# A change to a kernel

A Trainium2 kernel in raw Bass. Each change is traced through the code before it is run; then its result is given, and at the end why.

## The inputs

From the reference program:

~~~python
D_MODEL = 1024
BATCH = 1
SEQ = 256
DEPTH = 1
DEC_BATCH = 8
DEC_SEQ = 8
PAST_LEN = 2048
PAGE_SIZE = 128
D_MIX = D_MODEL
D_CONV = D_MIX // 2
D_HGRN = D_MIX - D_CONV
CONV_WIDTH = 3
CONV_GROUPS = 8
HGRN_EXPAND = 128
HGRN_HEADS = D_HGRN // HGRN_EXPAND
DK = HGRN_EXPAND
DV = D_HGRN // HGRN_HEADS
CHUNK = 64
N_EXPERTS = 32
TOP_K = 4
D_FF = D_MODEL
SWIGLU_LIMIT = 7.0
SWIGLU_ALPHA = 1.702
EPS = 1e-6
D_PROJ = 3 * D_CONV + 4 * D_HGRN
kernel_name = "hybrid_shortconv_hgrn2_moe_step"
_drawn_inputs = setup_inputs
def setup_inputs(seed: int = 0) -> dict:
    key = jax.random.key(seed)
    ks = jax.random.split(key, 24)
    nrm = lambda k, s, sc: jax.random.normal(k, s, jnp.float32) * sc
    return {
        "x_prompt": nrm(ks[0], (BATCH, SEQ, D_MODEL), 1.0),
        "x_sample": nrm(ks[1], (DEC_BATCH, DEC_SEQ, D_MODEL), 1.0),
        "state_conv": nrm(ks[2], (DEPTH, DEC_BATCH, CONV_WIDTH - 1, D_CONV), 1.0),
        "state_hgrn": nrm(ks[3], (DEPTH, DEC_BATCH, HGRN_HEADS, DK, DV), 0.3),
        "lb_logits": nrm(ks[4], (DEPTH + 1, D_HGRN), 0.5),
        "norm_mix_w": 1.0 + nrm(ks[5], (DEPTH, D_MODEL), 0.02),
        "w_in": nrm(ks[6], (DEPTH, D_MODEL, D_PROJ), D_MODEL ** -0.5),
        "conv_w": nrm(ks[7], (DEPTH, CONV_WIDTH, D_CONV), CONV_WIDTH ** -0.5),
        "conv_b": nrm(ks[8], (DEPTH, D_CONV), 0.01),
        "gnorm_w": 1.0 + nrm(ks[9], (DEPTH, D_HGRN), 0.02),
        "w_out": nrm(ks[10], (DEPTH, D_MIX, D_MODEL), D_MIX ** -0.5),
        "norm_ffn_w": 1.0 + nrm(ks[11], (DEPTH, D_MODEL), 0.02),
        "router_w": nrm(ks[12], (DEPTH, D_MODEL, N_EXPERTS), D_MODEL ** -0.5),
        "router_b": nrm(ks[13], (DEPTH, N_EXPERTS), 0.01),
        "w_gate": nrm(ks[14], (DEPTH, N_EXPERTS, D_MODEL, D_FF), D_MODEL ** -0.5),
        "b_gate": nrm(ks[15], (DEPTH, N_EXPERTS, D_FF), 0.01),
        "w_up": nrm(ks[16], (DEPTH, N_EXPERTS, D_MODEL, D_FF), D_MODEL ** -0.5),
        "b_up": nrm(ks[17], (DEPTH, N_EXPERTS, D_FF), 0.01),
        "w_down": nrm(ks[18], (DEPTH, N_EXPERTS, D_FF, D_MODEL), D_FF ** -0.5),
        "b_down": nrm(ks[19], (DEPTH, N_EXPERTS, D_MODEL), 0.01),
        "final_norm_w": 1.0 + nrm(ks[20], (D_MODEL,), 0.02),
    }
def setup_inputs(seed=0):
    import zlib
    import numpy as np
    out = dict(_drawn_inputs(seed))
    spreads = {}
    factors = {'b_gate': 8.0, 'b_up': 22.028, 'b_down': 8.0, 'final_norm_w': 8.622}
    for name, (base, spread) in spreads.items():
        noise = np.random.default_rng([zlib.crc32(name.encode()), seed]).standard_normal(out[name].shape)
        drawn = base * np.exp(spread * noise) if base else spread * noise
        out[name] = __import__('jax').numpy.asarray(drawn.astype(out[name].dtype))
    for name, factor in factors.items():
        out[name] = (out[name] * factor).astype(out[name].dtype)
    return out
~~~

## The kernel

This version passes the check below. Parts that the changes do not touch are left out, as marked.

~~~python
import concourse.bass as bass
from concourse import mybir
from contextlib import ExitStack
def hybrid_shortconv_hgrn2_moe_step(nc, A):
    f32, bf16, u8 = mybir.dt.float32, mybir.dt.bfloat16, mybir.dt.uint8
    i32, u32 = mybir.dt.int32, mybir.dt.uint32
    ALU, ACT, AX = mybir.AluOpType, mybir.ActivationFunctionType, mybir.AxisListType
    D = 1024
    KT = D // 128
    NP, NSEQ, LS = 256, 8, 8
    NT = NP + NSEQ * LS
    TOK = [(0, 128), (128, 128), (256, 64)]
    NH = 4
    E = 32
# ... lines 15 to 19 left out
    LIMIT, ALPHA, EPS = 7.0, 1.702, 1e-6
    NLEV = 7
    NR = 16
    W_CHUNK = {"f": (2, 8), "q": (4, 6), "i": (6, 10), "g": (8, 12), "cg": (10, 2), "vc": (12, 4), "bg": (14, 0)}
    L_S0, L_BIAS, L_WOUT, L_EXP = 0, 18, 20, 24
    LPE = 12
    PER_BODY = 4
    BODIES = E // PER_BODY
# ... lines 28 to 33 stand in the diff
    UNITS = ([("f", h) for h in range(NH)] + [("q", h) for h in range(NH)]
             + [("i", c, b) for c in range(2) for b in range(2)] + [("i", 0, 2)] + [("g", h) for h in range(NH)]
             + [("cg", c) for c in range(NH)] + [("vc", c) for c in range(NH)] + [("bg", c) for c in range(NH)])
    UIDX = {u: n for n, u in enumerate(UNITS)}
    UNITS_OF = [(len(UNITS) + 1) // 2, len(UNITS) // 2]
# ... lines 39 to 50 left out
    LAST = [0, 6, 3]
# ... lines 52 to 56 left out
    with ctx:
# ... lines 58 to 92 left out
        maskIn = view(R3, 3584, "p (l t) -> p l t", shape=(NLEV, 128), l=NLEV)
        h2f = view(R3, 0, "p (b d) -> p b d", shape=(2, D), b=2)
        kTok = view(R3, 1280, "p (n d) -> p n d", shape=(10, 128), n=10)
        stP = view(R3, 0, "p (h d) -> p h d", shape=(4, 128), h=4)
        tailT = view(R3, 4096, shape=(512,))
# ... lines 98 to 103 stand in the diff
        u = view(R4, 1280, "p (c t) -> p c t", shape=(4, NT + 2 + 2 * NSEQ), c=4)
        junk = view(R4, 0, shape=(D,))
        bias3 = R4[:, 0:1536].bitcast(bf16).rearrange("p (m d) -> p m d", m=3)
        oh = view(R4, 1536, "p (b k e) -> p b k e", shape=(3, TOPK, E), b=3, k=TOPK)
        PT = R4[:, 1920:1920 + NT].bitcast(bf16).rearrange("p (n t) -> p n t", n=2)
        consts = sb("consts", [128, 128 * 4 + 34 + 8 + 8 + 32])
        ident, tri, ones, iota2 = [consts[:, 128 * n:128 * n + 128] for n in range(4)]
# ... lines 111 to 145 left out
        ps = ctx.enter_context(nc.psum_tensor("ps", [128, 8, 512], f32))
# ... lines 147 to 158 left out
        wUsed = sem("w_used")
        xgMM, gtMM, xgTMM, hidTMM, scatMM = sem("xg_mm"), sem("gt_mm"), sem("xgT_mm"), sem("hidT_mm"), sem("scat_mm")
# ... lines 161 to 166 left out
        sigDone, xgOut, gtOut, hidTOut = sem("sig_done"), sem("xg_out"), sem("gt_out"), sem("hidT_out")
# ... lines 168 to 175 left out
        prep, gatesDone, aDone, uDone, tDone = sem("prep"), sem("gates_done"), sem("a_done"), sem("u_done"), sem("t_done")
        hidDone, xgTOut, accDone = sem("hid_done"), sem("xgT_out"), sem("acc_done")
        posShift, zeroed, moeDone, finDone, normed = sem("pos_shift"), sem("zeroed"), sem("moe_done"), sem("fin_done"), sem("normed")
        lastMM = sem("last_mm")
        yHigh, yRest, yMid, yLow = sem("y_high"), sem("y_rest"), sem("y_mid"), sem("y_low")
# ... lines 181 to 186 left out
        vSelDone, s0Scaled, tailIn, biasDone, biasPart, biasRest, ehDone = (sem("vsel_done"), sem("s0_scaled"), sem("tail_in"),
# ... lines 188 to 200 left out
            return v[:, :, 1, :] if len(ap.shape) == 2 else v[:, :, :, 1, :]
        START = 1
        def bank(h):
            return 2 + 2 * (h % 2) + h // 2
# ... lines 205 to 210 stand in the diff
            rounds = count_of_rounds(eng) if rounds is None else rounds
            with eng.If(rounds > 1):
                close_round(0)
                with eng.Fori(1, ROUNDS) as r:
# ... lines 215 to 225 left out
        def _(sp):
# ... lines 227 to 234 left out
            def load_in(L, col):
                sp.dma_start(slot_k(L, 256), w_in[:, :, 256 * col:256 * col + 256]).then_inc(ringIn[L % NR], 16)
            for b, (t0, n) in enumerate(TOK[:2]):
                sp.dma_start(xb[b], A["x_prompt"][0, t0:t0 + n, :]).then_inc(xIn[b], 16)
            sp.dma_start(ident, A["consts"][:, 0:128]).then_inc(identIn, 16)
# ... lines 240 to 258 left out
            for i in range(MPB):
                L = L_EXP + 4 * i
                s, e, m = L % NR, i // 3, i % 3
                if i < 4:
# ... lines 263 to 272 left out
                    sp.sem_inc(lateIn[s // 4], 16)
                elif i == FIRST:
                    for n, arrived in enumerate((ringIn[s], startIn[0], lateIn[s // 4], startIn[1])):
                        sp.wait_ge(wUsed, n + 1 + START)
                        load_quarter(e, m, s, n, arrived)
                else:
                    sp.wait_ge(wUsed, 4 * (i - 4) + 2 + START)
                    load_half(e, m, s, 0, ringIn[s])
                    sp.wait_ge(wUsed, 4 * (i - 4) + 4 + START)
                    load_half(e, m, s, 1, lateIn[s // 4])
            sp.sem_inc(endIn, 16)
# ... lines 284 to 289 stand in the diff
                        load_half(e, m, s, 0, ringIn[s])
                        if ends and i == MPB - 1:
                            sp.wait_ge(wUsed, used(3))
                            load_quarter(e, m, s, 2, lateIn[s // 4])
                            sp.wait_ge(wUsed, used(4))
                            load_quarter(e, m, s, 3, endIn)
                        else:
                            sp.wait_ge(wUsed, used(4))
                            load_half(e, m, s, 1, lateIn[s // 4])
                    else:
                        sp.wait_ge(wUsed, used(4))
                        load_matrix(e, m, s)
                        sp.sem_inc(lateIn[s // 4], 16)
                    if i == FIRST:
                        for arrived in startIn:
                            sp.sem_inc(arrived, 16)
                if not ends:
                    sp.sem_inc(endIn, 16)
            with sp.Fori(1, BODIES - FINE) as it:
                body(0, it)
            for n in range(BODIES - FINE, BODIES):
                body(0, n, halves=True, ends=n == BODIES - 1)
            sp.wait_ge(roundsDone, 1)
            def all_loads(r):
                with sp.Fori(0, BODIES) as it:
                    body(r * (LPE * E), it)
# ... lines 316 to 329 left out
        def _(pool):
            credit(pool, ehDone)
# ... lines 332 to 355 left out
            def pick(value, par):
                pool.sem_inc(aloneP, 1)
                pool.tensor_copy(eh[:, par, :], expCol[:, value].broadcast_to([128, SLOTS])).then_inc(ehDone, 1)
            pool.wait_ge(tailIn, 1)
            def one_round(r):
# ... lines 361 to 370 stand in the diff
        @block.scalar
        def _(act):
            credit(act, sigDone, xgOut, gtOut, hidTOut, yHigh, yMid)
            act.dma_start(parRows[:], A["par_rows"]).then_inc(parIn, 16)
# ... lines 375 to 377 left out
            for b in range(3):
# ... lines 379 to 388 left out
                act.activation(st[:, 3 + b:4 + b], total, ACT.Sqrt, bias=epsT[:], scale=1.0 / D).then_inc(rootDone, 1)
# ... lines 390 to 392 left out
            for item in SCHED:
# ... lines 394 to 399 left out
                if kind == "f":
                    h = item[1]
                    act.activation(fdec[:, h, :], src, ACT.Sigmoid)
                    act.activation(kS[:, h, :], src, ACT.Sigmoid, scale=-1.0).then_inc(out, 1)
                elif kind == "q":
                    act.activation(q[:, item[1], :], src, ACT.Copy).then_inc(out, 1)
                elif kind == "i":
                    _, c, b = item
                    act.wait_ge(maskOut, 1)
                    if b < 2:
                        act.activation(v[:, b, 256 * c:256 * c + 256], ps[:, n % 2, 0:256], ACT.Copy).then_inc(out, 1)
                    else:
                        act.activation(v[:, 2, 0:256], ps[:, n % 2, 0:256], ACT.Copy).then_inc(out, 1)
                elif kind == "g":
                    act.activation(g[:, item[1], :], src, ACT.Sigmoid).then_inc(gSig, 1)
                elif kind == "cg":
                    act.activation(cv[:, item[1], :], src, ACT.Copy).then_inc(out, 1)
                elif kind == "cross":
                    act.wait_ge(levMM, 2 * (NLEV + 1) + 1)
                    act.activation(sc[:, :, 256:384], ps[:, 6, :].rearrange("p (h t) -> p h t", h=4), ACT.Copy)\
                       .then_inc(crossOut, 1)
                elif kind == "o":
                    h = item[1]
                    act.wait_ge(oMM, h + 1)
                    act.activation(sc[:, h, 0:NT], ps[:, bank(h), 0:NT], ACT.Square).then_inc(oSq, 1)
                elif kind == "ss":
                    h = item[1]
                    act.wait_ge(ssMM, h + 1)
                    act.activation(sc[:, h, 0:NT], ps[:, 6 + h % 2, 0:NT], ACT.Sqrt, bias=epsT[:], scale=1.0 / 128).then_inc(oRoot, 1)
                elif kind == "ktok":
                    act.wait_ge(kTokMM, 1)
                    act.wait_ge(mixDone, NH)
                    act.activation(kTok[:, 0:8, :].rearrange("p n d -> p (n d)"), ps[:, 6:8, :].rearrange("p a n -> p (a n)"),
                                   ACT.Copy)
                    act.activation(kTok[:, 8:10, :].rearrange("p n d -> p (n d)"), ps[:, 2, 0:256], ACT.Copy).then_inc(kTokOut, 1)
                elif kind == "stp":
                    act.wait_ge(stPMM, 1)
                    act.activation(stP.rearrange("p h d -> p (h d)"), ps[:, 6, :], ACT.Copy).then_inc(stPOut, 1)
# ... lines 438 to 442 left out
            act.activation(b3, biasRaw[:, 0:3 * D], ACT.Copy).then_inc(biasPart, 1)
            act.wait_ge(biasRest, 1)
            act.activation(b3[64:128], biasRaw[64:128, 0:3 * D], ACT.Copy).then_inc(biasPart, 1)
            act.wait_ge(biasRest, 2)
            act.activation(b3[96:128], biasRaw[96:128, 0:3 * D], ACT.Copy).then_inc(biasDone, 1)
            act.wait_ge(stOut, 16)
            def keep_turned():
                act.wait_ge(x2TMM, 2)
                act.wait_ge(lgPartMM, 1)
                act.activation(x2T.rearrange("p k t -> p (k t)"), ps[:, 6:8, :].rearrange("p a n -> p (a n)"), ACT.Copy)\
                    .then_inc(x2TOut, 1)
            def keep_parts(b):
# ... lines 455 to 457 left out
                act.activation(lgPart, ps[:, 1, 0:128], ACT.Copy).then_inc(lgPartOut, 1)
# ... lines 459 to 463 left out
            def root2(b):
# ... lines 465 to 470 left out
                act.activation(st[:, 12 + b:13 + b], total, ACT.Sqrt, bias=epsT[:], scale=1.0 / D).then_inc(root2Done, 1)
            def part(b, p):
                act.wait_ge(resid if p else normed, b + 1)
                act.activation(h2p[:, p, b, 0:WIDE[b]], h2f[:, b % 2, 0:WIDE[b]], ACT.Copy).then_inc(partDone, 1)
# ... lines 475 to 497 left out
            act.activation(tailT[0:18, :], ps[0:18, 7, :], ACT.Copy).then_inc(tailTOut, 1)
# ... lines 499 to 501 left out
            def one_round(r):
                p0, e0 = r * (E + 1), r * E
                def keep_rows(m):
                    act.wait_ge(xgMM, m + 1 + START)
                    act.wait_ge(xgTMM, m + START)
                    act.activation(xgs, ps[:, 3, :], ACT.Copy).then_inc(xgOut, 1)
                def keep_slots(m, scattered, par):
                    act.wait_ge(gtMM, m + 1 + START)
                    act.wait_ge(scatMM, scattered + START)
                    act.activation(PT[:, par, :], ps[:, 5, 0:NT], ACT.Copy).then_inc(gtOut, 1)
                keep_rows(p0)
                keep_slots(p0, e0 * 3, 0)
                if isinstance(r, int):
# ... lines 515 to 537 stand in the diff
            bring_table(ACT.Sqrt, 3)
            for b in range(3):
                act.wait_ge(moeDone, b + 1)
                if b:
                    act.wait_ge(finSq, b)
# ... lines 543 to 549 left out
                act.activation(st[:, 3 + b:4 + b], total, ACT.Sqrt, bias=epsT[:], scale=1.0 / D).then_inc(finRoot, 1)
        @block.vector
        def _(dve):
# ... lines 553 to 557 left out
            def need(*done):
                for s, n in done:
                    dve.wait_ge(s, n)
            credit(dve, posShift, prep, gatesDone, yRest, yLow, aDone, uDone, tDone, hidDone, xgTOut, accDone)
            TT, TS, STT = dve.tensor_tensor, dve.tensor_scalar, dve.scalar_tensor_tensor
# ... lines 563 to 569 left out
            need(did(TT(fold[:], ident[:, 0:64], ident[:, 64:128], ALU.add), foldOut))
            did(TT(fours[:], fold[:, 0:32], fold[:, 32:64], ALU.add), foldOut)
            def scale_rows(b):
                dve.wait_ge(rootDone, b + 1)
                need(did(dve.reciprocal(st[:, 6 + b:7 + b], st[:, 3 + b:4 + b])))
                TS(xs[b], xb[b], st[:, 6 + b:7 + b], None, ALU.mult).then_inc(scaleDone, 1)
            LB, CW, CB, GN, NM, NF, NG = 0, 8, 20, 24, 28, 36, 44
            def norm_columns(b):
                t0, n = TOK[b]
                dve.wait_ge(xTMM, b + 1)
                if b < 2:
                    TT(hT[:, :, t0:t0 + n], ps[:, 2 + 2 * b:4 + 2 * b, :].rearrange("p a (k t) -> p (a k) t", t=128),
                       par[:, NM:NM + 8].unsqueeze(2).broadcast_to([128, 8, n]), ALU.mult).then_inc(hTOut, 1)
                else:
                    TT(hT[:, :, t0:t0 + n].rearrange("p (h c) t -> p h c t", h=2), ps[:, 6, :].rearrange("p (c h t) -> p h c t", c=4, h=2),
# ... lines 585 to 588 left out
            need(did(TT(lbW[:, 0, :], par[:, LB:LB + 4], par[:, LB + 4:LB + 8], ALU.max)))
            did(TT(lbW[:, 1:3, :], par[:, LB:LB + 8].rearrange("p (a h) -> p a h", a=2),
                   lbW[:, 0, :].unsqueeze(1).broadcast_to([128, 2, 4]), ALU.subtract), parOut)
# ... lines 592 to 601 left out
            need(did(TT(lbW[:, 3, :], lbW[:, 1, :], lbW[:, 2, :], ALU.add)))
            need(did(dve.reciprocal(lbW[:, 4, :], lbW[:, 3, :])))
            need(did(TT(lb[:], lbW[:, 1, :], lbW[:, 4, :], ALU.mult)))
            need(did(TS(oml[:], lb[:], -1.0, 1.0, ALU.mult, ALU.add)))
# ... lines 606 to 608 left out
            did(dve.tensor_copy(identb[:], ident))
# ... lines 610 to 618 left out
            for item in SCHED:
# ... lines 620 to 623 left out
                if kind == "f":
                    h = item[1]
                    dve.wait_ge(unitOut[n % 2], n // 2 + 1)
                    did(TS(fdec[:, h, :], fdec[:, h, :], oml[:, h:h + 1], lb[:, h:h + 1], ALU.mult, ALU.add))
                    kDone[h] = did(TS(kS[:, h, :], kS[:, h, :], oml[:, h:h + 1], None, ALU.mult), kScaled)
                elif kind == "g":
                    h = item[1]
                    dve.wait_ge(gSig, h + 1)
                    gateDone[h] = did(STT(g[:, h, :], src[:, 0:NT], par[:, GN + h:GN + h + 1], g[:, h, :], ALU.mult, ALU.mult), unitOut[n % 2])
# ... lines 633 to 641 left out
                elif kind == "bg":
# ... lines 643 to 649 left out
                    done = did(TS(cs, us[:, :, 0:8], w(0), par[:, CB + c:CB + c + 1], ALU.mult, ALU.add))
                    for j in (1, 2):
                        need(done)
                        did(STT(cp, u[:, c, j:NP + j], w(j), cp, ALU.mult, ALU.add))
                        done = did(STT(cs, us[:, :, j:8 + j], w(j), cs, ALU.mult, ALU.add))
                    dve.wait_ge(projMM, n + 1)
                    need(done)
                    TT(mixT[:, c, :], src[:, 0:NT], cv[:, c, :], ALU.mult).then_inc(unitOut[n % 2], 1)
# ... lines 658 to 694 left out
                elif kind == "ss":
# ... lines 696 to 699 left out
                    TT(mixT[:, NH + h, :], ps[:, bank(h), 0:NT], g[:, h, :], ALU.mult).then_inc(mixDone, 1)
# ... lines 701 to 708 left out
                elif kind == "sts":
# ... lines 710 to 712 left out
                    for half, h in enumerate((p, p + 2)):
                        TT(s0v[:, :, h, :], s0v[:, :, h, :],
                           ps[:, 2 + 2 * half:4 + 2 * half, :].rearrange("p a (b d) -> p (a b) d", d=128), ALU.add).then_inc(stSOut, 1)
# ... lines 716 to 723 left out
            TT(biasRaw[64:128, 0:3 * D], biasRaw[64:128, 0:3 * D], b3[64:128], ALU.subtract).then_inc(biasRest, 1)
            dve.wait_ge(biasPart, 2)
            dve.wait_ge(biasRest, 1)
            TT(biasRaw[96:128, 0:3 * D], biasRaw[96:128, 0:3 * D], b3[96:128], ALU.subtract).then_inc(biasRest, 1)
            WB = [0, 2, 4]
            def add_mixer(b):
                dve.wait_ge(woutMM, b + 1)
                mixed = ps[:, WB[b]:WB[b] + 2, :].rearrange("p a n -> p (a n)") if b < 2 else ps[:, WB[b], :]
                TT(xb[b], xb[b], mixed, ALU.add).then_inc(x2Done, 1)
# ... lines 733 to 740 left out
            def norm_rows(b):
# ... lines 742 to 744 left out
                TS(h2f[:, b % 2, 0:WIDE[b]], xb[b], st[:, 15 + b:16 + b], None, ALU.mult).then_inc(normed, 1)
            def remainder(b, p):
                hf = h2f[:, b % 2, 0:WIDE[b]]
                dve.wait_ge(partDone, 2 * b + 1 + p)
                if p == 0:
                    dve.wait_ge(normed, b + 1)
                    TT(hf, hf, h2p[:, 0, b, 0:WIDE[b]], ALU.subtract).then_inc(resid, 1)
                else:
                    dve.wait_ge(resid, b + 1)
                    TT(h2p[:, 2, b, 0:WIDE[b]], hf, h2p[:, 1, b, 0:WIDE[b]], ALU.subtract).then_inc(h2Parts, 1)
            def choose(b):
                four = [128, TOPK, E]
                dve.wait_ge(lgMM, b + 1)
                need(did(STT(lg[:, b, :], ps[:, LGB[b], E * b:E * b + E], st[:, 15 + b:16 + b], rb[:], ALU.mult, ALU.add)))
                need(did(dve.max(mx[:, b, :], lg[:, b, :])))
                need(did(dve.max_index(mi[:, b, :], mx[:, b, :], lg[:, b, :])))
                need(did(TT(oh[:, b], expId.unsqueeze(1).broadcast_to(four), mi[:, b, 0:4].unsqueeze(2).broadcast_to(four),
                            ALU.is_equal)))
                dve.tensor_reduce(sel[:, b, :], oh[:, b].rearrange("p k e -> p e k"), AX.X, ALU.max).then_inc(selDone, 1)
            def lower(b):
                did(TS(lg[:, b, 0:4], mx[:, b, 0:4], mx[:, b, 0:1], None, ALU.subtract), mxDone)
            def spread(b, col):
                if b < 2:
                    return TS(P[:, b, :], iota2, posm[:, b, col], None, ALU.is_equal)
                return TS(P[:, 2:4, :].rearrange("p n s -> p (n s)"), halfIota[:], posm[:, 2, col], None, ALU.is_equal)
            def place(b):
                dve.wait_ge(posMM, max(b + 1, 2))
                dve.wait_ge(selDone, b + 1)
                need(did(STT(posm[:, b, 0:E], ps[:, 5, 128 + E * b:128 + E * b + E], 1.0, sel[:, b, :], ALU.add, ALU.mult), posOut))
                return spread(b, slice(0, 1))
            def weigh(b0, b1):
# ... lines 776 to 778 left out
                need(did(dve.tensor_reduce(s_, e_, AX.X, ALU.add)))
                need(did(dve.reciprocal(s_, s_)))
                need(did(TT(e_, e_, s_.unsqueeze(2).broadcast_to([128, nb, 4]), ALU.mult)))
                need(did(TT(o_, o_, e_.unsqueeze(3).broadcast_to([128, nb, TOPK, E]), ALU.mult)))
                need(did(dve.tensor_reduce(comb[:, b0:b1, 0:E], o_.rearrange("p b k e -> p b e k"), AX.X, ALU.add)))
# ... lines 784 to 802 left out
            dve.wait_ge(xgMM, START)
            dve.wait_ge(gtMM, START)
            place(2).then_inc(prep, 1)
# ... lines 806 to 809 left out
            def count_rounds():
                need(did(dve.tensor_reduce(cmax[0:1, :], ps[0:1, 5, 256:256 + E], AX.X, ALU.max)))
                need(did(TS(st[0:1, 0:8], roundStart[0:1, :], cmax[0:1, 0:1], None, ALU.is_lt)))
                need(did(dve.tensor_reduce(cmax[0:1, :], st[0:1, 0:8], AX.X, ALU.add)))
                did(dve.tensor_copy(roundsT[0:1, :], cmax[0:1, :]), roundsDone)
            def one_round(r):
                p0, e0 = r * (E + 1), r * E
                def prepare(m, col):
                    dve.wait_ge(xgMM, m + START)
                    dve.wait_ge(gtMM, m + START)
                    for b in range(3):
                        ins = spread(b, col)
                    ins.then_inc(prep, 1)
                def keep_gates(m, col, par):
                    dve.tensor_copy(gates[:, par, :], comb[:, :, col].rearrange("p b o -> p (b o)")).then_inc(gatesDone, 1)
                def gathered(m):
                    dve.wait_ge(xgTMM, m + 1 + START)
                    TT(xgT.rearrange("p (c a s) -> p c a s", c=4, a=2),
                       ps[:, 3, :].rearrange("p (c a s) -> p c a s", c=4, a=2),
                       par[:, NG:NG + 8].rearrange("p (a c) -> p c a", a=2).unsqueeze(3).broadcast_to([128, 4, 2, SLOTS]),
                       ALU.mult).then_inc(xgTOut, 1)
                def add_rows(m0, e, par):
                    dve.wait_ge(gatesDone, m0 + START)
                    for b in range(3):
                        dve.wait_ge(scatMM, e * 3 + (b + 1) + START)
# ... lines 835 to 844 stand in the diff
                dve.wait_ge(posShift, r + START)
                if not isinstance(r, int):
                    prepare(p0, slice(0, 1))
                else:
# ... lines 849 to 851 left out
                    dve.memset(ysb[0], 0.0)
                    dve.memset(ysb[1], 0.0)
                    dve.memset(ysb[2], 0.0).then_inc(zeroed, 1)
                    dve.wait_ge(zeroed, 1)
                gathered(p0)
                if isinstance(r, int):
                    weigh(0, 3)
                keep_gates(p0, slice(0, 1), 0)
                if isinstance(r, int):
# ... lines 861 to 887 stand in the diff
                dve.wait_ge(accDone, (e0 + E) * 3 + START)
                dve.wait_ge(xgTOut, (r + 1) * (E + 1) + START)
                dve.sem_inc(aloneV, 1)
            rounds = []
# ... lines 892 to 894 left out
            def final_scale(b):
                dve.wait_ge(finRoot, b + 1)
                need(did(dve.reciprocal(st[:, 6 + b:7 + b], st[:, 3 + b:4 + b])))
                STT(yout[:, b, 0:WIDE[b]], xb[b], st[:, 6 + b:7 + b], fnw[b], ALU.mult, ALU.mult).then_inc(finDone, 1)
            for b in range(3):
                dve.wait_ge(lastMM, b + 1)
                rows = ps[:, LAST[b]:LAST[b] + 2, :].rearrange("p a n -> p (a n)") if b < 2 else ps[:, LAST[b], :]
                STT(xb[b], rows, gates[:, 1, b:b + 1], xb[b], ALU.mult, ALU.add).then_inc(moeDone, 1)
# ... lines 903 to 906 left out
        def _(pe):
            MM, TR = pe.matmul, pe.transpose
            credit(pe, wUsed, xgMM, gtMM, xgTMM, hidTMM, scatMM)
# ... lines 910 to 916 left out
            TR(ps[:, 0, 0:52], parRows[:], ident[0:52, 0:52]).then_inc(parMM, 1)
# ... lines 918 to 922 left out
            for b in range(3):
# ... lines 924 to 929 left out
                for k in range(WIDE[b] // 128):
                    ins = TR(ps[:, 2 + 2 * b + k // 4, 128 * (k % 4):128 * (k % 4) + 128], xs[b][:, 128 * k:128 * k + 128], ident)
# ... lines 932 to 934 left out
            for c in range(4):
                ins = TR(ps[:, 0, 64 + 16 * c:80 + 16 * c], histRows[0:16, 128 * c:128 * c + 128], ident[0:16, 0:16])
# ... lines 937 to 940 left out
            for item in SCHED:
# ... lines 942 to 967 left out
                elif kind == "lev":
# ... lines 969 to 979 left out
                    if l > NLEV - 2:
                        size = 1 << (l - 1)
                        for h in (p, p + 2):
                            for b in range(2):
                                for s0_ in range(0, 128, 2 * size):
                                    early, late = 128 * b + s0_, 128 * b + s0_ + size
                                    ins = MM(ps[s0_:s0_ + size, bank(h), late:late + size], kS[:, h, early:early + size],
# ... lines 987 to 1003 left out
                elif kind == "o":
# ... lines 1005 to 1011 left out
                    rows = slice(64 * half, 64 * half + 64)
# ... lines 1013 to 1055 left out
                elif kind == "sts":
# ... lines 1057 to 1060 left out
                    for n in range(4):
                        rows = slice(32 * n, 32 * n + 32)
# ... lines 1063 to 1082 left out
            def turn_x2(b):
# ... lines 1084 to 1086 left out
                for k in range(WIDE[b] // 128):
                    ins = TR(ps[:, 6 + k // 4, 128 * (k % 4):128 * (k % 4) + 128], xb[b][:, 128 * k:128 * k + 128], ident)
# ... lines 1089 to 1127 left out
            def gather_block(b):
                pe.wait_ge(h2Parts, b + 1)
                for part in range(3):
                    for half in range(2):
                        to = ps[64 * half:64 * half + 64, 3, :]
                        if b < 2:
                            ins = MM(in_fours(to), P[:, b, 0:SLOTS], half_of(h2p[:, part, b, :], half), start=(b == 0 and part == 0), stop=False)
                        else:
                            for at in range(2):
                                ins = MM(in_fours(to[:, 256 * at:256 * at + 256]), P[:, 2 + at, 0:SLOTS],
# ... lines 1138 to 1175 left out
            stay_busy(5)
            pe.wait_ge(biasDone, 1)
            def one_round(r):
                p0, e0 = r * (E + 1), r * E
# ... lines 1180 to 1186 stand in the diff
                def turn_gates(m):
                    pe.wait_ge(roundsDone, 1)
                    pe.wait_ge(prep, m + 1 + START)
                    pe.wait_ge(gtOut, m + START)
                    for b, (t0, n) in enumerate(TOK):
                        ins = MM(ps[:, 5, t0:t0 + n], P[0:n, b, :], identb[0:n, 0:n], start=True, stop=True)
                    ins.then_inc(gtMM, 1)
                def turn(m):
                    pe.wait_ge(xgOut, m + 1 + START)
                    for c in range(4):
                        ins = TR(ps[:, 3, 128 * c:128 * c + 128], fourth(xgs, c), ident)
                    ins.then_inc(xgTMM, 1)
                def scatter(b, e, par):
                    t0, n = TOK[b]
                    pe.wait_ge(accDone, e * 3 + b + START)
                    if n == 64:
                        pe.sem_inc(aloneT, 1)
                    for part in range(3):
                        for half in range(2):
                            to = ps[:, 6 + half, :] if b < 2 else ps[64 * half:64 * half + 64, 6, :]
# ... lines 1207 to 1223 stand in the diff
                            pe.wait_ge(lateIn[s // 4], (r * BODIES + it) * (16 * MPB // 4) + 16 * (i // 4) + 16)
                        if k in (2, 6) and i == FIRST:
                            pe.wait_ge(startIn[k // 4], (r * BODIES + it) * 16 + 16)
                        if k == 6 and i == MPB - 1:
                            pe.wait_ge(endIn, (r * BODIES + it) * 16 + 16)
                        w = ring[:, s, D * (k % 2):D * (k % 2) + D]
                        for half in range(2):
                            ins = MM(shape(ps[64 * half:64 * half + 64, bank, :]), lhs(k), cols(w, half),
                                     start=False, stop=(k == KT - 1))
                        if k % 2:
                            ins.then_inc(wUsed, 1)
                            if k // 2 < len(between):
                                between[k // 2]()
                def fourth(ap, c):
                    return ap.rearrange("p (q j) -> p j q", j=4)[:, c, :]
                half_c = lambda ap: (lambda k: ap[:, 128 * (k % 4) + 64 * (k // 4):128 * (k % 4) + 64 * (k // 4) + 64])
                gather(p0)
                turn_gates(p0)
                if isinstance(r, int):
                    stay_busy(1)
                turn(p0)
# ... lines 1245 to 1277 stand in the diff
                pe.wait_ge(yLow, e0 + E + START)
                pe.wait_ge(accDone, (e0 + E) * 3 + START)
                pe.wait_ge(xgTOut, p0 + (E + 1) + START)
                pe.wait_ge(gtOut, p0 + (E + 1) + START)
                pe.sem_inc(aloneT, 1)
# ... lines 1283 to 1285 left out
            pe.wait_ge(accDone, E * 3 + START)
            pe.wait_ge(xgTOut, (E + 1) + START)
            pe.wait_ge(gtOut, (E + 1) + START)
            for part, ready in enumerate((yHigh, yMid, yLow)):
                pe.wait_ge(ready, E + START)
                for b, (t0, n) in enumerate(TOK):
                    for half in range(2):
                        to = ps[:, LAST[b] + half, :] if b < 2 else ps[64 * half:64 * half + 64, LAST[b], :]
                        ins = MM(to, PT[64 * half:64 * half + 64, 1, t0:t0 + n],
                                 ysb[part][64 * half:64 * half + 64, :], start=(part == 0), stop=(part == 2))
# ... lines 1296 to 1305 left out
def _constants():
# ... lines 1307 to 1309 left out
    pick = (p[:, None] % 32 == np.arange(34)[None]) & (p[:, None] // 32 != 1)
    parts = [np.eye(128), p[:, None] < p[None], np.ones((128, 128)), np.broadcast_to(slots, (128, 128)), pick,
# ... lines 1312 to 1334 left out
~~~

## The check

Each version is built for the chip and then run in the instruction-level simulator with its race detector on. The run must end, and the outputs must be finite and agree with the reference within bounds. A version can fail by a data race, a semaphore race, a deadlock, NaN or inf, wrong values, a read of memory that it has not written, or a refusal by the build. The simulator fills memory that was never written with NaN and refuses most reads of bytes that still belong to an earlier tile.

## Change 1, to the kernel above

~~~diff
--- before.py
+++ after.py
@@ -28,6 +28,8 @@
     MPB = 3 * PER_BODY
     FINE = 2
     FIRST = 4
+    G30, U30, G31, U31, D30, D31 = range(MPB - 6, MPB)
+    LAST_TWO = {G31: (E - 1, 0), U31: (E - 1, 1), D30: (E - 2, 2)}
     def ring_value(L):
         special = (L_S0, L_S0 + 1, L_S0 + NR, L_S0 + NR + 1, L_BIAS, L_BIAS + 1)
         return 16 * sum(1 for q in range(L % NR, L + 1, NR) if q not in special)
@@ -98,6 +100,7 @@
         lgPart = view(R3, 2048, shape=(128,))
         x2T = view(R3, 3072, "p (k t) -> p k t", shape=(8, 128), k=8)
         ga, gs, gu, gt, xgs, xgT, hidT, yrest, hid = [view(R3, 512 * n, shape=(512,)) for n in range(9)]
+        hidT31 = ga
         ysb = R1[:, 4608:5120].bitcast(bf16).rearrange("p (s d) -> p s d", s=2)
         ysb = [ysb[:, 0, :], ysb[:, 1, :], R4[:, 2240:2496].bitcast(bf16)]
         cv = view(R4, 0, "p (c t) -> p c t", shape=(4, NT), c=4)
@@ -205,6 +208,8 @@
         def credit(eng, *sems):
             for s in sems:
                 eng.sem_inc(s, START)
+        def ahead(r):
+            return BODIES - 1 if isinstance(r, int) else BODIES
         def count_of_rounds(eng):
             return eng.value_load(roundsT[0:1, :], min_val=1, max_val=ROUNDS)
         def further_rounds(eng, one_round, close_round=lambda r: None, rounds=None):
@@ -284,6 +289,8 @@
             def body(first, it, halves=False, ends=False):
                 for i in range(MPB):
                     s, e, m = (L_EXP + 4 * i) % NR, it * PER_BODY + i // 3, i % 3
+                    if ends and i in LAST_TWO:
+                        e, m = LAST_TWO[i]
                     used = lambda n: (first + 4 * (i - 4) + n) + it * (LPE * PER_BODY) + START
                     if halves:
                         sp.wait_ge(wUsed, used(2))
@@ -361,10 +368,17 @@
                 pool.wait_ge(ehDone, r * (E + 1) + START)
                 pool.wait_ge(wUsed, r * (LPE * E) + START)
                 pick(slice(0, 1), 0)
-                with pool.Fori(0, BODIES) as it:
+                with pool.Fori(0, ahead(r)) as it:
                     for j in range(PER_BODY):
                         pool.wait_ge(wUsed, r * (LPE * E) + (it * (LPE * PER_BODY) + LPE * j) + START)
                         pick(bass.ds(it * PER_BODY + (j + 1), 1), (j + 1) % 2)
+                if isinstance(r, int):
+                    for j in range(PER_BODY - 1):
+                        e = E - PER_BODY + j
+                        pool.wait_ge(wUsed, LPE * e + START)
+                        pick(slice(e + 1, e + 2), (j + 1) % 2)
+                    pool.wait_ge(wUsed, LPE * E + START)
+                    pool.sem_inc(ehDone, 1)
             one_round(0)
             pool.wait_ge(roundsDone, 1)
             further_rounds(pool, one_round)
@@ -515,23 +529,43 @@
                     for b in range(3):
                         exps(b)
                     bring_table(ACT.Sigmoid, 2)
-                with act.Fori(0, BODIES) as it:
+                def sigmoid(e):
+                    act.wait_ge(aDone, e + 1 + START)
+                    act.wait_ge(hidDone, e + START)
+                    act.activation(gs, ga, ACT.Sigmoid, scale=ALPHA).then_inc(sigDone, 1)
+                def keep_hidden(e, to):
+                    act.wait_ge(hidTMM, e + 1 + START)
+                    if to is hidT:
+                        act.wait_ge(wUsed, e * LPE + START)
+                    act.activation(to, ps[:, 4, :], ACT.Copy).then_inc(hidTOut, 1)
+                def split_rows(e, used, rows):
+                    act.wait_ge(wUsed, used + START)
+                    act.wait_ge(scatMM, e * 3 + 3 + START)
+                    act.activation(ysb[0], rows, ACT.Copy).then_inc(yHigh, 1)
+                    act.wait_ge(yRest, e + 1 + START)
+                    act.activation(ysb[1], yrest, ACT.Copy).then_inc(yMid, 1)
+                def expert(e, m, j):
+                    sigmoid(e)
+                    keep_rows(m)
+                    keep_hidden(e, hidT)
+                    keep_slots(m, e * 3 + 3, (j + 1) % 2)
+                    split_rows(e, e * LPE + LPE, ps[:, 2, :])
+                with act.Fori(0, ahead(r)) as it:
                     for j in range(PER_BODY):
-                        e = e0 + (it * PER_BODY + j)
-                        m = p0 + (it * PER_BODY + (j + 1))
-                        act.wait_ge(aDone, e + 1 + START)
-                        act.wait_ge(hidDone, e + START)
-                        act.activation(gs, ga, ACT.Sigmoid, scale=ALPHA).then_inc(sigDone, 1)
-                        keep_rows(m)
-                        act.wait_ge(hidTMM, e + 1 + START)
-                        act.wait_ge(wUsed, e * LPE + START)
-                        act.activation(hidT, ps[:, 4, :], ACT.Copy).then_inc(hidTOut, 1)
-                        keep_slots(m, e * 3 + 3, (j + 1) % 2)
-                        act.wait_ge(wUsed, e * LPE + LPE + START)
-                        act.wait_ge(scatMM, e * 3 + 3 + START)
-                        act.activation(ysb[0], ps[:, 2, :], ACT.Copy).then_inc(yHigh, 1)
-                        act.wait_ge(yRest, e + 1 + START)
-                        act.activation(ysb[1], yrest, ACT.Copy).then_inc(yMid, 1)
+                        expert(e0 + (it * PER_BODY + j), p0 + (it * PER_BODY + (j + 1)), j)
+                if isinstance(r, int):
+                    for j in range(PER_BODY - 2):
+                        expert(E - PER_BODY + j, E - PER_BODY + j + 1, j)
+                    sigmoid(E - 2)
+                    keep_rows(E - 1)
+                    keep_hidden(E - 2, hidT)
+                    keep_slots(E - 1, 3 * (E - 1), 1)
+                    sigmoid(E - 1)
+                    keep_hidden(E - 1, hidT31)
+                    split_rows(E - 2, LPE * E - 4, ps[:, 2, :])
+                    split_rows(E - 1, LPE * E, ps[:, 5, :])
+                    act.sem_inc(xgOut, 1)
+                    act.sem_inc(gtOut, 1)
             one_round(0)
             act.wait_ge(roundsDone, 1)
             further_rounds(act, one_round)
@@ -835,10 +869,10 @@
                         dve.wait_ge(accDone, e * 3 + b + START)
                         rows = ps[:, 6:8, :].rearrange("p a n -> p (a n)") if b < 2 else ps[:, 6, :]
                         STT(xb[b], rows, gates[:, par, b:b + 1], xb[b], ALU.mult, ALU.add).then_inc(accDone, 1)
-                def split_rows(e):
+                def split_rows(e, rows):
                     dve.wait_ge(yHigh, e + 1 + START)
                     dve.wait_ge(yMid, e + START)
-                    TT(yrest, ps[:, 2, :], ysb[0], ALU.subtract).then_inc(yRest, 1)
+                    TT(yrest, rows, ysb[0], ALU.subtract).then_inc(yRest, 1)
                     dve.wait_ge(yMid, e + 1 + START)
                     dve.wait_ge(yRest, e + 1 + START)
                     TT(ysb[2], yrest, ysb[1], ALU.subtract).then_inc(yLow, 1)
@@ -861,27 +895,42 @@
                     dve.wait_ge(tailOut, 32)
                     dve.wait_ge(roundsDone, 1)
                     rounds.append(count_of_rounds(dve))
-                with dve.Fori(0, BODIES) as it:
+                def activate(e, g_used, u_used):
+                    dve.wait_ge(wUsed, g_used + START)
+                    TS(ga, ps[:, 0, :], LIMIT, None, ALU.min).then_inc(aDone, 1)
+                    dve.wait_ge(aDone, e + 1 + START)
+                    dve.wait_ge(sigDone, e + 1 + START)
+                    TT(gt, ga, gs, ALU.mult).then_inc(tDone, 1)
+                    dve.wait_ge(wUsed, u_used + START)
+                    TS(gu, ps[:, 1, :], LIMIT, -LIMIT, ALU.min, ALU.max).then_inc(uDone, 1)
+                    dve.wait_ge(tDone, e + 1 + START)
+                    dve.wait_ge(uDone, e + 1 + START)
+                    dve.wait_ge(hidTMM, e + START)
+                    STT(hid, gu, 1.0, gt, ALU.add, ALU.mult).then_inc(hidDone, 1)
+                def expert(e, m, j, col):
+                    prepare(m, col)
+                    add_rows(m - 1, e, (j + 1) % 2)
+                    activate(e, e * LPE + 4, e * LPE + 8)
+                    dve.wait_ge(accDone, e * 3 + 3 + START)
+                    keep_gates(m, col, (j + 1) % 2)
+                    gathered(m)
+                with dve.Fori(0, ahead(r)) as it:
                     for j in range(PER_BODY):
-                        e = e0 + (it * PER_BODY + j)
-                        m = p0 + (it * PER_BODY + (j + 1))
-                        prepare(m, bass.ds(it * PER_BODY + (j + 1), 1))
-                        add_rows(p0 + (it * PER_BODY + j), e, (j + 1) % 2)
-                        dve.wait_ge(wUsed, e * LPE + 4 + START)
-                        TS(ga, ps[:, 0, :], LIMIT, None, ALU.min).then_inc(aDone, 1)
-                        dve.wait_ge(aDone, e + 1 + START)
-                        dve.wait_ge(sigDone, e + 1 + START)
-                        TT(gt, ga, gs, ALU.mult).then_inc(tDone, 1)
-                        dve.wait_ge(wUsed, e * LPE + 8 + START)
-                        TS(gu, ps[:, 1, :], LIMIT, -LIMIT, ALU.min, ALU.max).then_inc(uDone, 1)
-                        dve.wait_ge(tDone, e + 1 + START)
-                        dve.wait_ge(uDone, e + 1 + START)
-                        dve.wait_ge(hidTMM, e + START)
-                        STT(hid, gu, 1.0, gt, ALU.add, ALU.mult).then_inc(hidDone, 1)
-                        dve.wait_ge(accDone, e * 3 + 3 + START)
-                        keep_gates(m, bass.ds(it * PER_BODY + (j + 1), 1), (j + 1) % 2)
-                        gathered(m)
-                        split_rows(e)
+                        expert(e0 + (it * PER_BODY + j), p0 + (it * PER_BODY + (j + 1)), j, bass.ds(it * PER_BODY + (j + 1), 1))
+                        split_rows(e0 + (it * PER_BODY + j), ps[:, 2, :])
+                if isinstance(r, int):
+                    for j in range(PER_BODY - 1):
+                        e = E - PER_BODY + j
+                        expert(e, e + 1, j, slice(e + 1, e + 2))
+                        if e < E - 2:
+                            split_rows(e, ps[:, 2, :])
+                    activate(E - 1, LPE * E - 12, LPE * E - 8)
+                    split_rows(E - 2, ps[:, 2, :])
+                    add_rows(E - 1, E - 1, 0)
+                    split_rows(E - 1, ps[:, 5, :])
+                    dve.sem_inc(prep, 1)
+                    dve.sem_inc(gatesDone, 1)
+                    dve.sem_inc(xgTOut, 1)
                 dve.wait_ge(prep, p0 + (E + 1) + START)
                 dve.sem_inc(aloneV, 1)
                 TS(posm[:], posm[:], -float(SLOTS), None, ALU.add).then_inc(posShift, 1)
@@ -1180,7 +1229,7 @@
                 def gather(m):
                     pe.wait_ge(prep, m + 1 + START)
                     pe.wait_ge(xgTOut, m + START)
-                    if not isinstance(m, int):
+                    if not isinstance(m, int) or m > 0:
                         gather_block(0)
                         gather_block(1)
                     gather_block(2).then_inc(xgMM, 1)
@@ -1207,17 +1256,17 @@
                             ins = MM(to, PT[64 * half:64 * half + 64, par, t0:t0 + n],
                                      ysb[part][64 * half:64 * half + 64, :], start=(part == 0), stop=(part == 2))
                     ins.then_inc(scatMM, 1)
-                def product(mat, bank, lhs, e, it, j, between=(), operand=None):
+                def product(mat, bank, lhs, e, it, j, between=(), operand=None, i=None):
                     shape, cols = (in_fours, half_of) if mat < 2 else (lambda ap: ap, lambda ap, half: ap[:, 512 * half:512 * half + 512])
                     for half in range(2):
                         MM(shape(ps[64 * half:64 * half + 64, bank, :]), eh[:, j % 2, :], cols(bias3[:, mat, :], half),
                            start=True, stop=False)
                     if operand:
                         pe.wait_ge(*operand)
+                    i = 3 * j + mat if i is None else i
                     for k in range(KT):
-                        n = LPE * j + 4 * mat + k // 2
+                        n = 4 * i + k // 2
                         s = (L_EXP + n) % NR
-                        i = 3 * j + mat
                         if k == 0:
                             pe.wait_ge(ringIn[s], (r * BODIES + it) * (16 * PER_BODY * LPE // NR) + ring_value(L_EXP + n))
                         if k == 4:
@@ -1245,33 +1294,57 @@
                 if isinstance(r, int):
                     stay_busy(3)
                 pe.wait_ge(zeroed, 1)
-                with pe.Fori(0, BODIES) as it:
+                def scatter_before(b, e, m0, j):
+                    if b == 0:
+                        pe.wait_ge(yLow, e + START)
+                        pe.wait_ge(yMid, e + START)
+                        pe.wait_ge(gtOut, m0 + START)
+                    scatter(b, e, (j + 1) % 2)
+                def turn_hidden(e):
+                    pe.wait_ge(hidDone, e + 1 + START)
+                    pe.wait_ge(hidTOut, e + START)
+                    for c in range(4):
+                        ins = TR(ps[:, 4, 128 * c:128 * c + 128], fourth(hid, c), ident)
+                    ins.then_inc(hidTMM, 1)
+                def gate_and_up(e, m, it, j):
+                    pe.wait_ge(ehDone, m + START)
+                    pe.wait_ge(xgTOut, m + START)
+                    pe.wait_ge(aDone, e + START)
+                    product(0, 0, half_c(xgT), e, it, j, [lambda: None] + [lambda b=b: scatter_before(b, e, m - 1, j) for b in range(3)])
+                    pe.wait_ge(uDone, e + START)
+                    product(1, 1, half_c(xgT), e, it, j)
+                    gather(m)
+                    turn_hidden(e)
+                    turn_gates(m)
+                    turn(m)
+                def down(e, it, j):
+                    pe.wait_ge(yRest, e + START)
+                    product(2, 2, half_c(hidT), e, it, j, operand=(hidTOut, e + 1 + START))
+                with pe.Fori(0, ahead(r)) as it:
                     for j in range(PER_BODY):
-                        e = e0 + (it * PER_BODY + j)
-                        m0 = p0 + (it * PER_BODY + j)
-                        m = p0 + (it * PER_BODY + (j + 1))
-                        def scatter_before(b, e=e, m0=m0, j=j):
-                            if b == 0:
-                                pe.wait_ge(yLow, e + START)
-                                pe.wait_ge(yMid, e + START)
-                                pe.wait_ge(gtOut, m0 + START)
-                            scatter(b, e, (j + 1) % 2)
-                        pe.wait_ge(ehDone, m + START)
-                        pe.wait_ge(xgTOut, m + START)
-                        pe.wait_ge(aDone, e + START)
-                        product(0, 0, half_c(xgT), e, it, j, [lambda: None] + [lambda b=b: scatter_before(b) for b in range(3)])
-                        pe.wait_ge(uDone, e + START)
-                        product(1, 1, half_c(xgT), e, it, j)
-                        gather(m)
-                        pe.wait_ge(hidDone, e + 1 + START)
-                        pe.wait_ge(hidTOut, e + START)
-                        for c in range(4):
-                            ins = TR(ps[:, 4, 128 * c:128 * c + 128], fourth(hid, c), ident)
-                        ins.then_inc(hidTMM, 1)
-                        turn_gates(m)
-                        turn(m)
-                        pe.wait_ge(yRest, e + START)
-                        product(2, 2, half_c(hidT), e, it, j, operand=(hidTOut, e + 1 + START))
+                        gate_and_up(e0 + (it * PER_BODY + j), p0 + (it * PER_BODY + (j + 1)), it, j)
+                        down(e0 + (it * PER_BODY + j), it, j)
+                if isinstance(r, int):
+                    it = BODIES - 1
+                    for j in range(PER_BODY - 1):
+                        e = E - PER_BODY + j
+                        gate_and_up(e, e + 1, it, j)
+                        if e < E - 2:
+                            down(e, it, j)
+                    e, j = E - 1, PER_BODY - 1
+                    pe.wait_ge(ehDone, e + 1 + START)
+                    pe.wait_ge(xgTOut, e + 1 + START)
+                    pe.wait_ge(aDone, e + START)
+                    product(0, 0, half_c(xgT), e, it, j, i=G31)
+                    pe.wait_ge(uDone, e + START)
+                    product(1, 1, half_c(xgT), e, it, j, i=U31)
+                    pe.wait_ge(yRest, e - 1 + START)
+                    product(2, 2, half_c(hidT), e - 1, it, j - 1, [lambda: None, lambda: turn_hidden(e)], (hidTOut, e + START), D30)
+                    pe.wait_ge(gtOut, e + 1 + START)
+                    product(2, 5, half_c(hidT31), e, it, j, [lambda: scatter_before(0, e, e, j), lambda: scatter_before(1, e, e, j),
+                                                            lambda: scatter_before(2, e, e, j)], (hidTOut, e + 1 + START), D31)
+                    for done in (xgMM, gtMM, xgTMM):
+                        pe.sem_inc(done, 1)
             def close_round(r):
                 p0, e0 = r * (E + 1), r * E
                 pe.wait_ge(yMid, e0 + E + START)
~~~

### Trace

1. Hunks in order.
 - Constants: position names 6..11 for the last six matrices, and `LAST_TWO`.
 - `hidT31 = ga` (R3 columns 0-511).
 - `ahead(r)`: 7 loop bodies when r is an int, 8 otherwise.
 - SP: (e, m) remapped at positions 8, 9, 10 of the last body.
 - Pool: a peeled tail of three picks, then a bare `ehDone` increment.
 - ACT: helpers and a peeled tail; bank 5 is read for expert 31; bare increments of `xgOut`, `gtOut`.
 - DVE: `split_rows` takes rows; `activate`/`expert` helpers; a tail; bare increments of `prep`, `gatesDone`, `xgTOut`.
 - PE: `gather` condition, `product(i=)`, a tail order G30 U30 G31 U31 D30 D31, with D31 into bank 5; bare increments of `xgMM`, `gtMM`, `xgTMM`.

2. Weight order. MPB = 12, so G30=6, U30=7, G31=8, U31=9, D30=10, D31=11. SP without the remap loads (30,2),(31,0),(31,1) at 8, 9, 10; with it (31,0),(31,1),(30,2), and 11 stays (31,2). PE consumes positions 6..11 in that order, and `n = 4 * i + k // 2` equals the old `LPE * j + 4 * mat + k // 2` by default. Ring slots, `ringIn`, `lateIn` and the `endIn` wait at i == 11 all follow position. SP's `used` is positional as well. Further rounds call `body` with ends False and PE runs 8 ordinary bodies, so the orders agree there too.

3. `wUsed` values without credit: D29 ends at 360, G30 364, U30 368, G31 372, U31 376, D30 380, D31 384. `activate(E - 1, LPE * E - 12, LPE * E - 8)` waits 372 and 376, right. `split_rows(E - 2, LPE * E - 4, ...)` waits 380, and the last one 384. `keep_hidden(30, hidT)` waits 360, when D29 has finished reading hidT.

4. Counts with START = 1. `prep`: 1 + place + 28 + 3 + bare 1 = 34, and `dve.wait_ge(prep, p0 + (E + 1) + START)` asks 34. `xgTOut`, `gtOut`, `xgOut`, `gatesDone`, `xgMM`, `gtMM`, `xgTMM`: 1 + 32 + 1 = 34 each. `ehDone`: 1 + 1 + 28 + 3 + 1 = 34, and Pool's next round asks 34. `hidTMM`, `hidTOut`, `yHigh`, `yMid`, `yLow`, `yRest`, `aDone` reach 33; `accDone`, `scatMM` 97. All final waits are reachable.

5. Can a bare increment stand in for a slower real one? The Trainium skill's PSUM page warns that a sequencer increment is no completion signal. PE's bare increments follow waits `gtOut` 33, `xgTOut` 33 and, in `turn(31)`, `xgOut` 33, so all three real matmul increments had landed. ACT's follow `wUsed` 385, which D31 reaches only past `gtOut` 33. Pool's follows `wUsed` 385, with G31 already past `ehDone` 33. DVE's `prep` and `xgTOut` are likewise proven by gather(31) and G31. `gatesDone`: keep_gates(31) has no printed wait of its own before the bare increment, but later DVE work (`activate(31)`, add_rows) was waited for, and the Trainium skill says the VectorE queue is strict FIFO. Closed for the printed waits.

6. Gates and slots parity. keep_gates(30) at j=1 writes par 0 and keep_gates(31) at j=2 par 1. `add_rows(E - 1, E - 1, 0)` reads par 0 for expert 30, waiting `gatesDone` 32 = 1 + 31. PT: keep_slots(30) par 0, `keep_slots(E - 1, 3 * (E - 1), 1)` par 1. Scatter in D31 has j=3, par 0, so expert 30. The final product uses PT par 1 and gates par 1, expert 31. eh: pick(31) writes par 1 after `wUsed` 361, when expert 29 is finished; G31, U31, D31 use j=3, par 1; D30 uses j-1=2, par 0, which nothing rewrites.

7. `gather`: m = 0 alone skips blocks 0 and 1. Tail m = 29, 30, 31 are ints above 0 and gather all three; without `or m > 0` they would have lost rows. Symbolic m is unchanged.

8. Deadlock over the tail? PE: gate_and_up(30), where turn_hidden(30) needs `hidDone` 32 from DVE activate(30), and turn(31) needs keep_rows(31), which ACT issues after sigmoid(30). Then G31 (`ehDone` 33, `xgTOut` 33, `aDone` 32), U31 (`uDone` 32), D30 (`yRest` 31 from split(29), `hidTOut` 32). Inside D30, turn_hidden(31) needs `hidDone` 33: DVE activate(31) needs G31, U31 and sigmoid(31), and ACT reaches that after keep_slots(31), whose `scatMM` 94 came in G30. D30 ends; D31 waits `gtOut` 33 and `hidTOut` 33, from ACT keep_hidden(31), ahead of split(30). In D31, scatter_before(0) needs `yLow` 32: ACT split(30) needs `wUsed` 381, available, and DVE split(30) follows activate(31). Scatter b=1 and b=2 wait `accDone` 95 and 96 from DVE add_rows(31), issued right after split(30). Then `wUsed` 385 frees ACT split(31). No cycle.

9. hidT31 over ga. ga for expert 31 is read by sigmoid(31) on ACT itself and by `TT(gt, ga, gs...)`; gt is waited by `tDone` 33 before hid, then `hidDone`, PE's transposes, `hidTMM` 33, and only then ACT writes. D31 reads after `hidTOut` 33. The next write of ga in round 1 waits `wUsed` 389. Both views are fp32 of 512 columns.

10. Bank 5. Its previous content is turn_gates(31), read by ACT keep_slots(31); D31 starts after `gtOut` 33. DVE's reads of counts in bank 5 precede `roundsDone`, waited in turn_gates. D31 opens with start on each 64-partition half over all 512 columns. ACT reads after `wUsed` 385; DVE after `yHigh` 33, so the two readers do not meet. Round 1 turn_gates waits `gtOut` 34 and close_round waits `yLow` 33. The final product's banks are 0, 1, 6, 7, 3, not 5.

11. Remaining buffers. G31 overwrites bank 0 after `aDone` 32, U31 bank 1 after `uDone` 32. gs(31) waits `hidDone` 32; gt and gu for 31 follow it through `sigDone` 33. hid(31) waits `hidTMM` 32. Bank 4 waits `hidTOut` 32; its transposes inside D30's open group in bank 2 touch another bank, so the has_written bits of bank 2 survive. ysb[0] for 30 waits `scatMM` 94 and for 31 97; ysb[2] for 31 follows add_rows(31), which waited 97. yrest waits `yMid`.

12. `aloneP` loses one increment in round 0; its waiters, if any, are in left-out lines and are not guessed at.

13. Nothing printed fails. The riskiest new access is D31 into bank 5, closed by `pe.wait_ge(gtOut, e + 1 + START)`; next is the reuse of ga, closed by the `hidTMM` wait. The residue is the bare increments under the race detector and unseen lines. The forecast is a pass.

Verdict before the run: it passes the check (chance of passing: 80 in 100).

### Result

The version passed the check.

## Why change 1 passed

A near version failed with a semaphore race:

~~~text
SemaphoreRace: Pool (I-633) increments semaphore 240:eh_done from 33 to 34 and is not ordered after PE (I-4367)'s wait for it >= 32, which can be met by Pool (I-629) (incremented it to 32) and also by this update: on hardware the wait may pass after either.
~~~

From that version to this one:

~~~diff
--- before.py
+++ after.py
@@ -378,4 +378,5 @@
                         pool.wait_ge(wUsed, LPE * e + START)
                         pick(slice(e + 1, e + 2), (j + 1) % 2)
+                    pool.wait_ge(wUsed, LPE * E + START)
                     pool.sem_inc(ehDone, 1)
             one_round(0)
~~~

The delicate place is Pool's bare `pool.sem_inc(ehDone, 1)`, which replaces the last pick. Counting the credit of 1, `pick` of expert 30 raises `ehDone` to 32, `pick` of expert 31 to 33, and the bare increment to 34.

PE's `pe.wait_ge(ehDone, m + START)` asks 32 for expert 30, whose m is 31. Before G31, `pe.wait_ge(ehDone, e + 1 + START)` asks 33.

In the near version the bare increment followed the pick of 31, which waits only for `wUsed` 361, the end of D29. PE passes its wait for 32 after D29, so nothing put the increment after that wait. The message names this pair: Pool's update from 33 to 34 and PE's wait for 32.

The deciding rule is this: an increment that can also meet a wait must be ordered after it or after the increments that the wait counted, and here it was ordered after neither. The PSUM page gives the likely physical reason: a sequencer increment waits only for earlier instructions to be dispatched. It could therefore count before a `tensor_copy` into `eh` has completed.

`pool.wait_ge(wUsed, LPE * E + START)` asks 385, which PE raises only at the end of D31, after both `ehDone` waits. A chip run of either version is not run.

The trace in hindsight. Step 5 decided it: "Pool's follows `wUsed` 385, with G31 already past `ehDone` 33" names the line that separates the two versions. It asked whether a bare increment can stand in for a slower real one, but did not name the wait for 32 that the near version's message reports.



The recount agrees: D29 ends at 360 uses and D31 at 384, or 361 and 385 with the credit; `ehDone` ends at 1 + 1 + 28 + 3 + 1 = 34. The pass settles, in the simulator, the doubt about bare increments in step 13. Step 12 rested on left-out lines for `aloneP`; the pass shows no failure from them.

To carry over. Where a peeled loop tail makes up a semaphore's count with a bare sequencer increment, check that it is ordered after every wait that it could help to meet, earlier thresholds included, through a wait on something the waiting engine signals later, or after the increments that such a wait counts.
